# A change to a kernel

A Trainium2 kernel in raw Bass. Each change is traced through the code before it is run; then its result is given, and at the end why.

## The inputs

From the reference program:

~~~python
D_MODEL = 1024
BATCH = 1
SEQ = 512
DEPTH = 2
DEC_BATCH = 1
DEC_SEQ = 32
PAST_LEN = 128
CHUNK = 64
Q_BLOCK = 128
HEAD_DIM = 64
ROPE_THETA = 10000.0
NORM_EPS = 1e-6
A_HEADS = 6
IDX_HEADS = 4
IDX_DIM = 64
TOPK_MAX = 256
B_HEADS = 6
FORGET_BIAS_INIT = 3.0
POOL_WINDOWS = (2, 4, 8, 16)
POOL_GROUPS = 4
POOL_GROUP_DIM = 64
POOL_WIDTH = POOL_GROUPS * POOL_GROUP_DIM
POOL_HIST = max(POOL_WINDOWS) - 1
D_FF = 2816
N_EXPERTS = 8
TOP_K_EXPERTS = 2
D_FF_EXPERT = 1408
N_DENSE = (DEPTH + 1) // 2
N_MOE = DEPTH // 2
IN_SIZES = (A_HEADS * HEAD_DIM, HEAD_DIM, HEAD_DIM, IDX_HEADS * IDX_DIM, IDX_HEADS, IDX_DIM,
            B_HEADS * HEAD_DIM, B_HEADS * HEAD_DIM, B_HEADS * HEAD_DIM, B_HEADS, POOL_WIDTH, 3 * D_MODEL)
IN_SPLITS = tuple(int(v) for v in np.cumsum(IN_SIZES)[:-1])
N_IN = int(sum(IN_SIZES))
kernel_name = 'hybrid_streaming_encoder_step'
~~~

The reference program's inputs, by name, type and shape:

~~~text
x_prompt: float32 [1, 512, 1024]
x_sample: float32 [1, 32, 1024]
cache_a_kvi: float32 [2, 1, 128, 3, 64]
cache_b_kv: float32 [2, 1, 128, 2, 6, 64]
cache_b_logf: float32 [2, 1, 128, 6]
state_c_pool: float32 [2, 1, 15, 256]
c_prompt: float32 [1, 1024]
c_sample: float32 [1, 1024]
ada_w: float32 [2, 1024, 6144]
ada_b: float32 [2, 6144]
norm_mix_g: float32 [2, 1024]
w_in: float32 [2, 1024, 5322]
b_forget: float32 [2, 6]
pool_w: float32 [2, 4, 64, 64]
pool_scale: float32 [2, 256]
w_br_a: float32 [2, 384, 1024]
w_br_b: float32 [2, 384, 1024]
w_br_c: float32 [2, 256, 1024]
w_out: float32 [2, 1024, 1024]
norm_ffn_g: float32 [2, 1024]
ffn_w_gate: float32 [1, 1024, 2816]
ffn_w_up: float32 [1, 1024, 2816]
ffn_w_down: float32 [1, 2816, 1024]
moe_router_w: float32 [1, 1024, 8]
moe_router_b: float32 [1, 8]
moe_w_gate: float32 [1, 8, 1024, 1408]
moe_w_up: float32 [1, 8, 1024, 1408]
moe_w_down: float32 [1, 8, 1408, 1024]
final_norm_g: float32 [1024]
~~~

## The kernel

This version passes the check below. Parts that the changes do not touch are left out, as marked.

~~~python
import numpy as np
import concourse.bass as bass
from concourse import mybir
from concourse.alu_op_type import AluOpType as ALU
from contextlib import ExitStack
FP = mybir.dt.float32
BF = mybir.dt.bfloat16
FR = mybir.dt.float32r
ACT = mybir.ActivationFunctionType
AX = mybir.AxisListType
ds = bass.ds
P = 128
D = 1024
KD = D // P
SEQ, DEC, PAST = 512, 32, 128
NTOK = SEQ + DEC
HALF = NTOK // 2
DEPTH = 2
TILES = SEQ // P + 1
SAMPLE = TILES - 1
HD = 64
AH = BH = 6
IH = 4
CHUNK = 64
K_PROMPT = min(256, SEQ // 4)
K_SAMPLE = min(256, (DEC + PAST) // 4)
NEXP = 8
FEXP = 1408
FLO = 6
FB = FEXP // P
HALVES = 2
TOP = 2
CAP = 176
CH = CAP // 2
MAX_PASS = NEXP + TOP * NTOK // CAP + 1
NWB = 4
NORM_EPS = 1e-6
NEG = -1e30
LOWEST = -3e38
AQ, AK, AV, IQ = 0, 384, 448, 512
IW, IK = 768, 772
BQ, BK, BV = 836, 1220, 1604
BF_, CU, GL = 1988, 1994, 2250
ZW = GL
ZB = 250
ZITER, ZBODY = 3, 3
GITER, GBODY = 3, 4
N_IN = GL + 3 * D
PW = 256
HIST = 15
NSLOT = 4
SLOT = 2048
V_ADAB, V_NMIX, V_NFFN, V_PSC, V_FIN, V_C, V_ROWS = 0, 48, 56, 64, 66, 74, 90
M_SH1, M_SC1, M_G1, M_SH2, M_SC2, M_G2 = 0, 8, 16, 24, 32, 40
KW = [128, 256, 384, 512, PAST + DEC]
ROWS = [P, P, P, P, DEC]
MOFF = [0, 128, 384, 768, 1280]
MTOT = 1440
KEYS = SEQ + PAST + DEC
KCOL = [0, 0, 0, 0, SEQ]
def tok(t):
    return slice(t * P, t * P + ROWS[t])
def keycol(t):
    return slice(t * P, (t + 1) * P) if t < SAMPLE else slice(SEQ + PAST, KEYS)
class Ring:
    def __init__(self):
        self.n = {"begun": 0, "split": 0}
        self.fills, self.last, self.plan = [0] * NSLOT, [None] * NSLOT, {}
    def phase(self, name, iters, dmas, kind="begun", slots=NSLOT):
        n, per, after, own, before = len(dmas), [0] * NSLOT, [], [], []
# ... lines 71 to 85 left out
    def slot(self, name, j):
        return j % self.plan[name][-1]
    def released(self, name, it, j, back):
        return it * self.plan[name][5] + (self.plan[name][1] + j - back + 2)
    def ghost(self):
        self.n["begun"] += 1
    def full(self, name, it, j):
        _, _, fills, per, after, _, _, _, slots = self.plan[name]
        return (it * per[j % slots] + (fills[j % slots] + after[j])) * 16
    def value(self, kind, index):
        return index + 2 if kind == "begun" else index * 2 + 2
    def free(self, name, it, j, late=0):
        kind, first, _, _, _, n, own, before, slots = self.plan[name]
        if j >= slots:
            return [(kind, self.value(kind, it * n + (first + j - slots + late)))]
        out = []
        if own[j] is not None and not (isinstance(it, int) and it == 0):
            out.append((kind, self.value(kind, it * n + (first - own[j]))))
        if before[j] is not None:
            out.append((before[j][0], self.value(*before[j])))
        return out
class Chain:
    def __init__(self, eng, sem):
        self.eng, self.sem, self.base, self.k = eng, sem, 0, 0
    def link(self, ins):
        self.k += 1
        ins.then_inc(self.sem, 1)
        self.eng.wait_ge(self.sem, self.base + self.k)
    def enter(self, it, start, per):
        self.total = self.base + self.k
        self.base, self.k, self.per = (it - start) * per + self.total, 0, per
    def after_loop(self, iters, per):
        self.base, self.k = iters * per + self.total, 0
    def leave(self, iters):
        assert self.k == self.per, (self.k, self.per)
        self.base, self.k = self.total + iters * self.per, 0
def encoder_step(nc, t_in, t_out):
    ring = Ring()
    for L in range(DEPTH):
# ... lines 125 to 134 left out
    with ctx:
# ... lines 136 to 138 left out
        ctx.enter_context(nc.sbuf_tensor("arena", [P, size // 4], FP))
        place = {"next": start}
        def sb(name, shape, dt=FP, over=None):
            n = int(np.prod(shape[1:])) * (2 if dt == BF else 4)
            n += -n % 32
            if over is None:
                at = place["next"]
                place["next"] += n
                assert place["next"] <= start + size, name
            else:
                at, room = place[over]
                assert n <= room, name
            place[name] = (at, n)
            return nc.alloc_sbuf_tensor_at(name, shape, dt, offset=at)
        def sem(name):
            return ctx.enter_context(nc.semaphore(name))
# ... lines 155 to 204 left out
        def over_gates(name, shape, dt):
            place["_piece"] = (g_at["next"], g_at["end"] - g_at["next"])
            t = sb(name, shape, dt, over="_piece")
            g_at["next"] = place[name][0] + place[name][1]
            return t
# ... lines 210 to 218 left out
        xin = z[:, :, 0:D]
# ... lines 220 to 223 left out
        SOFF = [None, 0, 256, 640, 1152]
# ... lines 225 to 264 left out
        ps = ctx.enter_context(nc.psum_tensor("ps", [P, 8, 512], FP))
        def pair(i):
            return ps[:, 2 * i:2 * i + 2, 0:HALF]
        def halves(ap):
            return ap.rearrange("p (a n) -> p a n", a=2)
# ... lines 270 to 296 left out
        sq_ready, ms_ready, v_ready, root_ready = sem("sq_ready"), sem("ms_ready"), sem("v_ready"), sem("root_ready")
        normed, h_ready = sem("normed"), sem("h_ready")
        x_upd = sem("x_upd")
# ... lines 300 to 321 left out
        y_ready, y_evac = sem("y_ready"), sem("y_evac")
        outs_done, y_sent = sem("outs_done"), sem("y_sent")
        act_chain, dve_chain = sem("act_chain"), sem("dve_chain")
        NZ = ZITER * ZBODY * TILES
        NATT = TILES * 2 * AH
        NTM = TILES * 2
        def xu(L, stage):
            base = sum(KD * (1 + HALVES) for l in range(L))
            return base + {"start": 0, "out": KD, "ffn": KD * (1 + HALVES)}[stage]
        fexp_base = [0, HALVES]
        items = [(t, m, h) for t in (SAMPLE, 0, 1, 2, 3) for m in range(2) for h in range(AH)]
        def key_blocks(t):
            if t == SAMPLE:
                return [(0, PAST, "past"), (PAST, DEC, SAMPLE)]
            return [(s * P, P, s) for s in range(t + 1)]
        at_groups = [("past", None)] + [(kind, t) for t in range(TILES) for kind in ("a", "bq", "bk")]
        at_on_act = [kind in ("a", "bk") for kind, _ in at_groups]
        N_AT = len(at_groups)
        N_AT_ACT = sum(at_on_act)
        N_AT_DVE = N_AT - N_AT_ACT
        NPW = 2 * (ZITER * ZBODY + GITER * GBODY)
        def proj_halves(name, it, j):
            kind, L = name
            if kind == "z":
                return it * (2 * ZBODY) + (NPW * L + 2 * j + 1)
            return it * (2 * GBODY) + (NPW * L + 2 * ZITER * ZBODY + 2 * j + 1)
        def proj_parts(name, j):
            if name[0] == "z":
                return wz[:, j, :], slotsR[:, j, 0:KD * ZB], ZB
            return slotsR[:, 3 - j % 2, :], slotsR[:, j % 2, :], 2 * P
        def order(j):
            return 1 - j if j < 2 else j
        def ahead(it, b):
            j = b + 2 - (FB + KD)
            return (it, b + 2) if j < 0 else (it + 1, order(j))
        block = ctx.enter_context(nc.Block())
        @block.sync
        def _(sp):
            sp.dma_start(xin[:, 0:SAMPLE, :], t_in["x_prompt"][0].rearrange("(t p) d -> p t d", p=P)).then_inc(x_loaded, 16)
            sp.dma_start(xin[0:DEC, SAMPLE, :], t_in["x_sample"][0]).then_inc(x_loaded, 16)
            def fill(name, it, j, pieces, late=0):
                for kind, value in ring.free(name, it, j, late):
                    sp.wait_ge(block_begun if kind == "begun" else w_split, value)
                for dst, src in pieces:
                    sp.dma_start(dst, src).then_inc(slot_full[ring.slot(name, j)], 16)
            def cols(j, w, n=NSLOT):
                return slots[:, j % n, 0:KD * w].rearrange("p (k n) -> p k n", k=KD)
            for L in range(DEPTH):
# ... lines 370 to 373 left out
                def ada_fill(it):
                    for j in range(4):
                        fill(("ada", L), it, j, [(cols(j, 256), ada[:, :, ds(it * 1024 + j * 256, 256)])])
                if L == 0:
                    ada_fill(0)
                with sp.Fori(1 if L == 0 else 0, 6) as it:
                    if L == 0:
                        for j in range(4):
                            sp.wait_ge(block_begun, it * 4 + (j - 2))
                            sp.dma_start(cols(j, 256), ada[:, :, ds(it * 1024 + j * 256, 256)]).then_inc(slot_full[j], 16)
                    else:
                        ada_fill(it)
# ... lines 386 to 401 left out
                def ffn_fill(it, e=None, blocks=range(FB + KD)):
                    for j in blocks:
                        slot = slots[:, j % NSLOT, :]
                        if j < FB:
                            gu = slot.rearrange("p (w k n) -> p w k n", w=2, k=KD)
                            if L == 0:
                                srcs = [t_in[n][0].rearrange("(k p) n -> p k n", p=P)[:, :, ds(it * FEXP + j * P, P)]
                                        for n in ("ffn_w_gate", "ffn_w_up")]
                            else:
                                srcs = [t_in[n][0, ds(e, 1)].rearrange("e (k p) n -> p (e k) n", p=P)[:, :, j * P:(j + 1) * P]
                                        for n in ("moe_w_gate", "moe_w_up")]
                            fill(("ffn", L), it, j, [(gu[:, w], srcs[w]) for w in range(2)], late=int(L == 1 and j == NSLOT))
                        else:
                            d0 = (j - FB) * P
                            dst = slot[:, 0:FB * P].rearrange("p (f n) -> p f n", f=FB)
                            if L == 0:
                                src = t_in["ffn_w_down"][0, ds(it * FEXP, FEXP)].rearrange("(f p) n -> p f n", p=P)
                            else:
                                src = t_in["moe_w_down"][0, ds(e, 1)].rearrange("e (f p) n -> p (e f) n", p=P)
                            fill(("ffn", L), it, j, [(dst, src[:, :, d0:d0 + P])])
                if L == 0:
                    for it in range(HALVES):
                        ffn_fill(it)
                else:
                    sp.wait_ge(table_ready, 1)
                    passes = sp.value_load(etab[0:1, MAX_PASS:MAX_PASS + 1], min_val=NEXP, max_val=MAX_PASS - 1)
                    with sp.Fori(0, passes) as it:
                        expert = sp.value_load(etab[0:1, ds(it, 1)], min_val=0, max_val=NEXP - 1)
                        ffn_fill(it, expert)
                    ffn_fill(passes, 0, range(2))
            sp.wait_ge(y_evac, 2 * TILES)
            sp.dma_start(t_out["y_prompt"][0].rearrange("(t p) d -> p t d", p=P), xin[:, 0:SAMPLE, :]).then_inc(y_sent, 16)
            sp.dma_start(t_out["y_sample"][0], xin[0:DEC, SAMPLE, :]).then_inc(y_sent, 16)
            sp.wait_ge(y_sent, 32)
            sp.wait_ge(outs_done, 160 * DEPTH)
        @block.gpsimd
        def _(pool):
            G = nc.gpsimd
            for L in range(DEPTH):
                for r, n, src in ((V_ADAB, 48, t_in["ada_b"][L]), (V_NMIX, 8, t_in["norm_mix_g"][L]),
                                  (V_NFFN, 8, t_in["norm_ffn_g"][L]), (V_PSC, 2, t_in["pool_scale"][L]),
                                  (V_FIN, 8, t_in["final_norm_g"]), (V_C, 8, t_in["c_prompt"][0]),
                                  (V_C + 8, 8, t_in["c_sample"][0])):
                    pool.dma_start(vrow[r:r + n, L, :], src.rearrange("(r n) -> r n", n=P)).then_inc(vrow_loaded, 16)
            for dst, src in ((ident, "c_ident"), (tri, "c_tri")):
                pool.dma_start(dst[:, :], t_in[src]).then_inc(consts_loaded, 16)
            pool.dma_start(cs[:, :, :, :].rearrange("p t a f -> p (t a f)"), t_in["c_rope"]).then_inc(consts_loaded, 16)
            pool.dma_start(bfb[:, :, :].rearrange("p l h -> p (l h)"),
# ... lines 450 to 452 left out
            for L in range(DEPTH):
# ... lines 454 to 459 left out
                def low(name, it, j):
                    high, low_part, w = proj_parts(name, j)
                    raw = slots[:, ring.slot(name, j), 0:KD * w]
                    for half in range(2):
                        c = slice(half * 4 * w, (half + 1) * 4 * w)
                        pool.wait_ge(pw_high, proj_halves(name, it, j) + half)
                        G.tensor_tensor(low_part[:, c], raw[:, c], high[:, c].bitcast(FP), ALU.subtract).then_inc(pw_split, 1)
# ... lines 467 to 475 left out
                    def rows(name):
                        a = t_out[name][L, 0]
                        return a
# ... lines 479 to 495 left out
                with pool.Fori(1, GITER) as it:
                    for j in range(GBODY):
                        low(("gates", L), it, j)
            pool.wait_ge(ot_evac, DEPTH * NTM)
            pool.dma_start(iota[:, :], t_in["c_iota"]).then_inc(iota_loaded, 16)
            pool.wait_ge(table_ready, 1)
# ... lines 502 to 511 left out
        def _(pe):
            mm = nc.tensor.matmul
            def landed(name, it, j):
                pe.wait_ge(slot_full[j % NSLOT], ring.full(name, it, j))
# ... lines 516 to 532 left out
            pe.wait_ge(memsets, 1)
            def norm_sums(n, releases=False):
                for k in range(KD):
                    pe.wait_ge(sq_ready, KD * n + k + 1)
                    for h in range(2):
                        last = mm(ps[:, h, 0:HALF], ones[:, :], sqs[n % 2][:, k, h * HALF:(h + 1) * HALF],
                                  start=(k == 0), stop=(k == KD - 1))
                        if releases and k == h == 0:
                            last.then_inc(block_begun, 1)
                last.then_inc(ms_ready, 1)
            def features(out_pair, lhs, rhs, nk, begins=False, each=None):
                for k in range(nk):
                    if each:
                        each(k)
                    for h in range(2):
                        last = mm(ps[:, 2 * out_pair + h, 0:HALF], lhs(k), rhs(k)[:, h * HALF:(h + 1) * HALF],
                                  start=(k == 0), stop=(k == nk - 1))
                        if begins and k == h == 0:
                            last.then_inc(block_begun, 1)
                return last
            for L in range(DEPTH):
                if L == 0:
                    pe.wait_ge(csil_ready, 1)
                else:
                    pe.wait_ge(x_upd, xu(L - 1, "ffn"))
                with pe.Fori(0, 6) as it:
                    for j in range(4):
                        landed(("ada", L), it, j)
                        w = slots[:, j, :].rearrange("p (k n) -> p k n", k=KD)
                        for k in range(KD):
                            last = mm(ps[0:2, j, 0:256], csil[:, k, :], w[:, k, :], start=(k == 0), stop=(k == KD - 1))
                            if k == 0:
                                last.then_inc(block_begun, 1)
                        last.then_inc(ada_row, 1)
                        for i in ([j - 1] if j else []) + ([3] if j == 3 else []):
                            pe.wait_ge(ada_copied, it * 4 + (24 * L + i + 1))
                            for f in range(2):
                                last = mm(ps[:, 7, ds(it * 16 + (i * 4 + f * 2), 2)], mrow[:, i, f * P:(f + 1) * P],
                                          ident[0:2, 0:2], start=True, stop=True)
                            last.then_inc(ada_done, 1)
                norm_sums(2 * L)
                pe.wait_ge(hl_ready, KD * (L + 1))
                with pe.Fori(0, ZITER) as it:
                    for j in range(ZBODY):
                        wh, wl, _ = proj_parts(("z", L), j)
                        for t in range(TILES):
                            g = j * TILES + t
                            if g >= TILES - 1:
                                pe.wait_ge(z_evac, it * (ZBODY * TILES) + (NZ * L + g - TILES + 2))
                            for k in range(KD):
                                if t == 0 and k % 4 == 0:
                                    pe.wait_ge(pw_split, proj_halves(("z", L), it, j) + k // 4)
                                for i, (h, w) in enumerate(((hH, wh), (hH, wl), (hL, wh))):
# ... lines 586 to 714 left out
                def transposes(j):
                    t, m, h = items[j]
                    pe.wait_ge(p_ready, base + j + 1)
                    if j >= 2:
                        pe.wait_ge(pt_evac, base + j - 1)
                    r = ROWS[t]
                    for b, (c0, kr, _) in enumerate(key_blocks(t)):
                        last = nc.tensor.transpose(ps[0:kr, 3 + j % 2, b * P:b * P + r],
                                                   probs[j % 2][0:r, c0:c0 + kr], ident[0:r, 0:r])
                        if b == len(key_blocks(t)) - 1:
                            last.then_inc(pt_ready, 1)
                        yield
# ... lines 727 to 799 left out
                with pe.Fori(0, 2) as it:
                    pe.wait_ge(m_ready, KD * (L + 1))
                    for j in range(2):
                        landed(("out", L), it, j)
                        w = slots[:, j, :].rearrange("p (k n) -> p k n", k=KD)
                        for f in range(2):
                            g = 2 * j + f
                            if g == 3:
                                pe.wait_ge(x_upd, it * 4 + (xu(L, "start") + 1))
                            last = features(g, lambda k: w[:, k, f * P:(f + 1) * P], lambda k: gT[:, k, :], KD, f == 0)
                            last.then_inc(r_ready, 1)
                    pe.wait_ge(x_upd, it * 4 + (xu(L, "start") + 3))
                pe.wait_ge(x_upd, xu(L, "out"))
                norm_sums(2 * L + 1, releases=True)
                pe.wait_ge(h_ready, KD * (2 * L + 2))
                if L == 1:
# ... lines 816 to 855 left out
                    U = 2 * (FB + KD)
                    w0 = HALVES * U
                    def gather(n):
                        pe.wait_ge(pick_ready, n + 1)
                        for k in range(KD):
                            b = 4 + k % 2
                            if k == 0:
                                pe.wait_ge(x_upd, (n - 1) * KD + xu(L, "out") if not isinstance(n, int) else xu(L, "out"))
                            if k >= 2:
                                pe.wait_ge(gath_evac, n * KD + (k - 1))
# ... lines 866 to 875 left out
                    with pe.Fori(0, passes) as it:
                        def unit(bank, j, w, nk, rhs, first, final):
                            u = 2 * j + w
                            pe.wait_ge(w_split, it * U + (w0 + 2 * order(j) + w + 1))
                            for k in range(nk):
                                a, b = first and k == 0, final and k == nk - 1
                                parts = [(0, 2 * CAP), (1, CAP)]
                                for part, n in parts[::-1] if b else parts:
                                    last = mm(ps[:, bank, 0:n], wE[u % NWB][:, part, k * P:(k + 1) * P],
                                              rhs(k).rearrange("p a n -> p (a n)")[:, 0:n],
                                              start=a and part == 0, stop=b and part == 0)
                            last.then_inc(unit_done[0], 1)
# ... lines 888 to 897 left out
                        def to_tokens(d):
                            pe.wait_ge(yc_ready, it * KD + (d + 1))
                            if d >= 2:
                                pe.wait_ge(y_split, it * KD + (d - 1))
                            for c in range(2):
                                last = nc.tensor.transpose(ps[0:CH, 2 + d % 2, c * P:(c + 1) * P],
                                                           yT[:, d % 2, c * CH:(c + 1) * CH], ident[:, :])
                            last.then_inc(ytok_ready, 1)
                        def scatter(d):
# ... lines 907 to 911 left out
                            if d >= 2:
                                pe.wait_ge(x_upd, it * KD + (xu(L, "out") + d - 1))
                            for h in range(2):
                                i = 0
# ... lines 916 to 935 left out
                def split_product(out_pair, buf, nk, rhs, first, last_part, each=None):
                    for k in range(nk):
                        if each:
                            each(k)
                        for h in range(2):
                            c = slice(h * HALF, (h + 1) * HALF)
                            for i, (a, b) in enumerate(((0, 0), (0, 1), (1, 0))):
                                last = mm(ps[:, 2 * out_pair + h, 0:HALF], wR[:, buf, a, k * P:(k + 1) * P], rhs(k, b)[:, c],
                                          start=(first and k == 0 and i == 0), stop=(last_part and k == nk - 1 and i == 2))
                    last.then_inc(unit_done[buf], 1)
                with pe.Fori(0, HALVES) as it:
                    n0 = fexp_base[L]
                    units = 2 * (FB + KD)
                    def unit_split(j, w):
                        pe.wait_ge(w_split, it * units + (n0 * units + 2 * j + w + 1))
                    for f in range(FB):
                        q = 2 * (f % 2)
                        if f < 2:
                            pe.wait_ge(x_upd, it * KD + (xu(L, "out") - (1 if f == 0 else 0)))
                        else:
                            pe.wait_ge(sg_ready, it * FB + (n0 * FB + f - 1))
                        unit_split(f, 0)
                        split_product(q, 0, KD, lambda k, b: hR[:, b, k, :], True, True)
                        if f == 0:
                            pe.wait_ge(x_upd, it * KD + xu(L, "out"))
                        if f >= 2:
                            pe.wait_ge(hid_ready, it * FB + (n0 * FB + f - 1))
                        unit_split(f, 1)
                        split_product(q + 1, 1, KD, lambda k, b: hR[:, b, k, :], True, True)
                    for d in range(KD):
                        if d < 2:
                            pe.wait_ge(hid_ready, it * FB + (n0 * FB + FB - 1))
                        elif d >= 4:
                            pe.wait_ge(x_upd, it * KD + (xu(L, "out") + d - 3))
                        def hid_there(k):
                            if d == 0 and k == FB - FLO - 1:
                                pe.wait_ge(hid_ready, it * FB + (n0 * FB + FB))
# ... lines 973 to 975 left out
                        split_product((d + 2) % 4, 1, FB - FLO, lambda k, b: hidR[:, b, FLO + k, :], False, True, hid_there)
            pe.wait_ge(x_upd, passes * KD + xu(DEPTH - 1, "out"))
            norm_sums(2 * DEPTH)
            pe.wait_ge(h_ready, KD * (2 * DEPTH + 1))
            for t in range(TILES):
                for g in range(2):
                    i = 2 * t + g
                    if i >= 8:
                        pe.wait_ge(y_evac, i - 7)
                    for q in range(4):
                        last = nc.tensor.transpose(ps[0:ROWS[t], i % 8, q * P:(q + 1) * P], hT[:, 4 * g + q, tok(t)],
# ... lines 987 to 989 left out
        def _(act):
            ch = Chain(act, act_chain)
            A = nc.scalar.activation
# ... lines 993 to 995 left out
                    A(xT[:, 4 * g:4 * g + 4, tok(t)],
                      ps[:, (2 * t + g) % 8, :].rearrange("p (q n) -> p q n", q=4)[:, :, 0:ROWS[t]], ACT.Copy)\
                        .then_inc(xt_evac, 1)
            act.wait_ge(vt_evac, 1)
            A(csil[:, :, :], vecT[:, 0, V_C:V_C + 16].rearrange("p (s k) -> p k s", s=2), ACT.Silu).then_inc(csil_ready, 1)
            def squares(n, x_there):
                for k in range(KD):
                    if x_there is not None:
                        act.wait_ge(x_upd, x_there + k + 1)
                    elif k == 0:
                        act.wait_ge(xt_evac, 10)
                    A(sqs[n % 2][:, k, :], xT[:, k, :], ACT.Square).then_inc(sq_ready, 1)
            def norm(n, gain, shift, stage_mod, split=False):
                act.wait_ge(v_ready, n + 1)
                A(oT[:, 1, :], oT[:, 0, :], ACT.Sqrt).then_inc(root_ready, 1)
                if stage_mod:
                    act.wait_ge(mod_ready, stage_mod)
                for k in range(KD):
                    act.wait_ge(normed, KD * n + k + 1)
                    for s, c in ((0, slice(0, SEQ)), (1, slice(SEQ, NTOK))):
                        if shift is None:
                            last = A(hT[:, k, c], hT[:, k, c], ACT.Copy, scale=gain(k, s))
                        else:
                            last = A(hT[:, k, c], hT[:, k, c], ACT.Identity, scale=gain(k, s), bias=shift(k, s))
                    last.then_inc(h_ready, 1)
                    if split:
                        act.wait_ge(h_ready, KD * n + k + 1)
                        A(hH[:, k, :], hT[:, k, :], ACT.Copy).then_inc(hh_ready, 1)
                        if k == 1:
                            proj_high(("z", n // 2), 0, 0)
            for L in range(DEPTH):
                def proj_high(name, it, j):
                    high, _, w = proj_parts(name, j)
                    raw = slots[:, ring.slot(name, j), 0:KD * w]
                    act.wait_ge(slot_full[ring.slot(name, j)], ring.full(name, it, j))
                    act.wait_ge(block_begun, ring.released(name, it, j, ZBODY if name[0] == "z" else 2))
                    for half in range(2):
                        c = slice(half * 4 * w, (half + 1) * 4 * w)
                        A(high[:, c], raw[:, c], ACT.Copy).then_inc(pw_high, 1)
                squares(2 * L, xu(L - 1, "ffn") - KD if L else None)
                with act.Fori(0, 6) as it:
                    for j in range(4):
                        act.wait_ge(ada_row, it * 4 + (24 * L + j + 1))
                        A(mrow[:, j, :], ps[0:2, j, 0:256], ACT.Copy).then_inc(ada_copied, 1)
                norm(2 * L, lambda k, s: scl[:, 0, k, s:s + 1],
                     lambda k, s: mod[:, M_SH1 + k, s:s + 1], L + 1, split=True)
                def z_blocks(it):
                    for j in range(ZBODY):
                        for t in range(TILES):
                            act.wait_ge(z_ready, it * (ZBODY * TILES) + (NZ * L + j * TILES + t + 1))
                            A(z[0:ROWS[t], t, ds(it * (ZBODY * ZB) + j * ZB, ZB)], ps[0:ROWS[t], t, 0:ZB], ACT.Copy)\
                                .then_inc(z_evac, 1)
                            if t == 0:
# ... lines 1049 to 1076 left out
                def gate_blocks(it):
                    for g in range(2 * GBODY):
                        if g % 2 == 0:
                            j = g // 2
                            if j + 1 < GBODY:
                                proj_high(("gates", L), it, j + 1)
                            elif not isinstance(it, int):
                                proj_high(("gates", L), it + 1, 0)
                        act.wait_ge(g_ready, it * 8 + (24 * L + g + 1))
                        A(gT[:, ds(it * 8 + g, 1), :].rearrange("p e (a n) -> p (e a) n", a=2), pair(g % 4), ACT.Sigmoid)\
                            .then_inc(g_evac, 1)
# ... lines 1088 to 1102 left out
                def ot_copy(j):
                    t, m, h = items[j]
                    tm = j // AH
                    act.wait_ge(ot_ready, NTM * L + tm + 1)
                    A(oT[:, 3 * m:3 * m + 3, tok(t)],
                      ps[:, 7, 0:384].rearrange("p (q n) -> p q n", q=3)[:, :, 0:ROWS[t]], ACT.Copy).then_inc(ot_evac, 1)
# ... lines 1109 to 1111 left out
                    tm = i // AH
                    act.wait_ge(mx_ready, base + i + 1)
                    if i >= 2:
                        act.wait_ge(pt_ready, base + i - 1)
                    if h == 0 and tm >= 2:
                        act.wait_ge(o_evac, NTM * L + tm - 1)
                    A(probs[i % 2][0:r, 0:w], ps[0:r, i % 3, 0:w], ACT.Exp, bias=nmax[0:r, i % 12:i % 12 + 1],
                      accum_out=rsum[0:r, tm % 2, h:h + 1]).then_inc(p_ready, 1)
                    if i >= 5 and (i - 5) % AH == AH - 1:
                        ot_copy(i - 5)
                ot_copy(NATT - 1)
                squares(2 * L + 1, xu(L, "start"))
                norm(2 * L + 1, lambda k, s: scl[:, 1, k, s:s + 1],
                     lambda k, s: mod[:, M_SH2 + k, s:s + 1], 0)
                if L == 1:
                    act.wait_ge(rexp_in, 1)
                    A(rt[5], rt[5], ACT.Exp).then_inc(rexp_out, 1)
                    for i in range(2 * TILES):
                        t, g = i // 2, i % 2
                        act.wait_ge(ht_ready, i + 1)
                        if t == SAMPLE:
                            act.wait_ge(tokpad, 1)
                        A(hTok[0:ROWS[t], 0, t, g * 512:(g + 1) * 512], ps[0:ROWS[t], i % 4, :], ACT.Copy)\
                            .then_inc(htok_high, 1)
                    act.wait_ge(gt_ready, 1)
                    A(rowT[:, 0:SEQ], ps[0:NEXP, 6, :], ACT.Copy)
                    A(rowT[:, SEQ:NTOK], ps[0:NEXP, 7, 0:DEC], ACT.Copy).then_inc(gt_evac, 1)
                    for e in range(NEXP):
                        act.wait_ge(gb_ready, e + 1)
# ... lines 1141 to 1144 left out
                    U = 2 * (FB + KD)
                    w0, done0 = HALVES * U, HALVES * (FB + KD)
                    def gathered(n):
                        for k in range(KD):
                            act.wait_ge(gath_ready, n * KD + (k + 1))
                            A(hg[:, k, :, :], ps[:, 4 + k % 2, 0:2 * CAP].rearrange("p (a n) -> p a n", a=2), ACT.Copy)\
                                .then_inc(gath_evac, 1)
                        act.wait_ge(gc_ready, n + 1)
                        A(gcomp, ps[:, 6, 0:CAP], ACT.Copy).then_inc(gc_evac, 1)
                    def high(n, j, w):
                        u = 2 * j + w
                        if w == 0:
                            act.wait_ge(slot_full[j % NSLOT], ring.full(("ffn", L), n, j))
                        if j >= 2:
                            act.wait_ge(unit_done[0], n * U + (done0 + u - NWB + 1))
                        elif not isinstance(n, int):
                            act.wait_ge(unit_done[0], n * U + (done0 + w + 1 - (2 if j == 0 else 4)))
                        size = KD * P if j < FB else (FLO if w == 0 else FB - FLO) * P
                        c0 = w * (KD * P if j < FB else FLO * P)
                        A(wE[u % NWB][:, 0, 0:size], slots[:, j % NSLOT, c0:c0 + size], ACT.Copy).then_inc(w_high, 1)
# ... lines 1165 to 1167 left out
                    with act.Fori(0, passes) as it:
                        def gate_half(f):
                            act.wait_ge(unit_done[0], it * U + (done0 + 2 * f + 1))
                            if f >= 2:
                                act.wait_ge(sg_ready, it * FB + (2 * FB + f - 1))
                            A(gsum[f % 2], ps[:, f % 2, CAP:2 * CAP], ACT.Copy).then_inc(g_half, 1)
                        def up_half(f):
                            act.wait_ge(unit_done[0], it * U + (done0 + 2 * f + 2))
                            if f >= 1:
                                act.wait_ge(hid_ready32, it * FB + f)
                            A(usum, ps[:, 2 + f % 2, CAP:2 * CAP], ACT.Copy).then_inc(u_half, 1)
                        def y_half_part(d):
                            act.wait_ge(unit_done[0], it * U + (done0 + 2 * (FB + d) + 2))
                            if d >= 2:
                                act.wait_ge(ytok_ready, it * KD + (d - 1))
                            A(yT[:, d % 2, :], ps[:, d % 2, CAP:2 * CAP], ACT.Copy).then_inc(y_half, 1)
                        def silu(f):
                            act.wait_ge(gsum_ready, it * FB + (f + 1))
                            if f >= 2:
                                act.wait_ge(hid_ready32, it * FB + (f - 1))
                            A(sge[f % 2], gsum[f % 2], ACT.Silu).then_inc(sg_ready, 1)
                        def hid_high_part(f):
                            act.wait_ge(hid_ready32, it * FB + (f + 1))
                            A(hidE[:, f, 0, :], hide[f % 2], ACT.Copy).then_inc(hid_high, 1)
                        def y_high_part(d):
                            act.wait_ge(ytok_ready, it * KD + (d + 1))
                            if d >= 2:
                                act.wait_ge(sc_ready, it * KD + (d - 1))
                            A(yR[:, d % 2, 0, :, :], ps[0:CH, 2 + d % 2, 0:2 * P].rearrange("p (c n) -> p c n", c=2),
                              ACT.Copy).then_inc(y_high, 1)
# ... lines 1198 to 1218 left out
                with act.Fori(0, HALVES) as it:
                    n0 = fexp_base[L]
                    nb = FB + KD
                    def high(j, w):
                        if w == 0:
                            act.wait_ge(slot_full[j % NSLOT], ring.full(("ffn", L), it, j))
                        if j:
                            act.wait_ge(unit_done[w], it * nb + (n0 * nb + j))
                        else:
                            act.wait_ge(x_upd, it * KD + xu(L, "out"))
                        n = KD * P if j < FB else (FLO if w == 0 else FB - FLO) * P
                        c0 = w * (KD * P if j < FB else FLO * P)
                        A(wR[:, w, 0, 0:n], slots[:, j % NSLOT, c0:c0 + n], ACT.Copy).then_inc(w_high, 1)
                    def silu(f):
                        act.wait_ge(unit_done[0], it * nb + (n0 * nb + f + 1))
                        if f >= 2:
                            act.wait_ge(hid_ready, it * FB + (n0 * FB + f - 1))
                        A(halves(sg[f % 2]), pair(2 * (f % 2)), ACT.Silu).then_inc(sg_ready, 1)
                    for j in range(FB + KD):
                        high(j, 0)
                        if 1 <= j <= FB:
                            silu(j - 1)
                        high(j, 1)
            squares(2 * DEPTH, passes * KD + (xu(DEPTH - 1, "out") - KD))
            norm(2 * DEPTH, lambda k, s: vecT[:, 0, V_FIN + k:V_FIN + k + 1], None, 0)
            for i in range(2 * TILES):
                t, g = i // 2, i % 2
                act.wait_ge(y_ready, i + 1)
                A(xin[0:ROWS[t], t, g * 512:(g + 1) * 512], ps[0:ROWS[t], i % 8, :], ACT.Copy).then_inc(y_evac, 1)
        @block.vector
        def _(dve):
            ch = Chain(dve, dve_chain)
            V = nc.vector
            V.memset(ones[:, :], 1.0).then_inc(memsets, 1)
            ch.link(V.memset(amask[:, 0:P], 0.0))
            ch.link(V.memset(amask[0:HD, HD:P], NEG))
            ch.link(V.memset(logf[:, :, :], 0.0))
# ... lines 1256 to 1258 left out
            ch.link(V.tensor_scalar(cmask[:, :], score[:, 0:P], NEG, None, ALU.mult))
            ch.link(V.tensor_tensor(sel[:, :], ident[:, 0:BH], ident[:, 32:32 + BH], ALU.add))
            ch.link(V.tensor_tensor(sel[:, :], sel[:, :], ident[:, 64:64 + BH], ALU.add))
            V.tensor_copy(identb[:, :], ident[:, :]).then_inc(identb_ready, 1)
            dve.wait_ge(vt_ready, 1)
            V.tensor_copy(vecT[:, :, :], ps[:, 0:2, 0:V_ROWS]).then_inc(vt_evac, 1)
            def stats(n):
                v, s, r, t = (oT[:, i, :] for i in range(4))
                dve.wait_ge(ms_ready, n + 1)
                V.tensor_scalar(halves(v), pair(0), 1.0 / D, NORM_EPS, ALU.mult, ALU.add).then_inc(v_ready, 1)
                dve.wait_ge(root_ready, n + 1)
                ch.link(V.reciprocal(r, s))
                ch.link(V.tensor_tensor(t, r, r, ALU.mult))
                ch.link(V.tensor_tensor(t, t, v, ALU.mult))
                ch.link(V.tensor_scalar(t, t, -0.5, 1.5, ALU.mult, ALU.add))
                ch.link(V.tensor_tensor(r, r, t, ALU.mult))
                for k in range(KD):
                    V.tensor_tensor(hT[:, k, :], xT[:, k, :], r, ALU.mult).then_inc(normed, 1)
            for L in range(DEPTH):
                dve.wait_ge(ada_done, 24 * (L + 1))
                bias = vecT[:, L, V_ADAB:V_ADAB + 48].unsqueeze(2).to_broadcast([P, 48, 2])
                ch.link(V.tensor_tensor(mod[:, :, :], ps[:, 7, 0:96].rearrange("p (b s) -> p b s", s=2), bias, ALU.add))
                for i, (sc0, g0) in enumerate(((M_SC1, V_NMIX), (M_SC2, V_NFFN))):
                    gain = vecT[:, L, g0:g0 + KD].unsqueeze(2).to_broadcast([P, KD, 2])
                    last = V.scalar_tensor_tensor(scl[:, i], mod[:, sc0:sc0 + KD, :], 1.0, gain, ALU.add, ALU.mult)
                last.then_inc(mod_ready, 1)
                stats(2 * L)
                for k in range(KD):
                    dve.wait_ge(hh_ready, KD * L + k + 1)
                    V.tensor_tensor(hL[:, k, :], hT[:, k, :], hH[:, k, :].bitcast(FP), ALU.subtract).then_inc(hl_ready, 1)
                tmpf = oT[:, :, :].rearrange("p k n -> p (k n)")
                ropes = [6 * L]
                def rope(c0, nh):
                    for a, b, r in ((0, SAMPLE, P), (SAMPLE, TILES, DEC)):
                        n = b - a
                        v = z[0:r, a:b, c0:c0 + nh * HD].rearrange("p t (h u f) -> p t h u f", h=nh, u=2)
                        x1, x2 = v[:, :, :, 0, :], v[:, :, :, 1, :]
                        cos = cs[0:r, a:b, 0, :].unsqueeze(2).to_broadcast([r, n, nh, 32])
                        sin = cs[0:r, a:b, 1, :].unsqueeze(2).to_broadcast([r, n, nh, 32])
# ... lines 1298 to 1441 left out
                        def blk(i):
                            return gT[:, ds(it * 4 + (i * KD + d), 1), :].rearrange("p e n -> p (e n)")
# ... lines 1444 to 1451 left out
                def residual(pr, k, gate):
                    for s, hh, a, b in ((0, 0, 0, HALF), (0, 1, HALF, SEQ), (1, 1, SEQ, NTOK)):
                        x = xT[:, k, a:b]
                        last = V.scalar_tensor_tensor(x, ps[:, 2 * pr + hh, a - hh * HALF:b - hh * HALF],
                                                      mod[:, gate + k, s:s + 1], x, ALU.mult, ALU.add)
                    last.then_inc(x_upd, 1)
                for d in range(KD):
                    dve.wait_ge(r_ready, KD * L + d + 1)
                    residual(d % 4, d, M_G1)
                dve.wait_ge(x_upd, xu(L, "out"))
                stats(2 * L + 1)
                dve.wait_ge(outs_done, 160 * (L + 1))
# ... lines 1464 to 1468 left out
                if L == 1:
                    lg, eq, gt, rk, pre, ex, ga, c2 = rt
                    V.memset(hTok[:, :, SAMPLE, :].bitcast(FP), 0.0).then_inc(tokpad, 1)
                    dve.wait_ge(rl_ready, 1)
                    ch.link(V.memset(lg, 0.0))
# ... lines 1474 to 1532 left out
                    U = 2 * (FB + KD)
                    w0, done0 = HALVES * U, HALVES * (FB + KD)
                    def select(n, e):
                        V.tensor_copy(gcol, ga[:, :, ds(e, 1)].rearrange("p t e -> p (t e)"))
                        ch.link(V.tensor_scalar(rcol, rowno[:, :, ds(e, 1)].rearrange("p t e -> p (t e)"),
                                                cpass[:, ds(n, 1)], None, ALU.add))
                        for t in range(TILES):
                            last = V.tensor_scalar(pick[:, t, :], iota[:, 0:CAP], rcol[:, t:t + 1], None, ALU.is_equal)
                        last.then_inc(pick_ready, 1)
# ... lines 1542 to 1545 left out
                    def low(n, j, w):
                        u = 2 * j + w
                        dve.wait_ge(w_high, n * U + (w0 + 2 * order(j) + w + 1))
                        size = KD * P if j < FB else (FLO if w == 0 else FB - FLO) * P
                        c0 = w * (KD * P if j < FB else FLO * P)
                        V.tensor_tensor(wE[u % NWB][:, 1, 0:size], slots[:, j % NSLOT, c0:c0 + size],
                                        wE[u % NWB][:, 0, 0:size].bitcast(FP), ALU.subtract).then_inc(w_split, 1)
                    for j, w in ((1, 0), (1, 1), (0, 0), (0, 1)):
                        low(0, j, w)
                    with dve.Fori(0, passes) as it:
# ... lines 1556 to 1558 left out
                        def gate_sum(f):
                            dve.wait_ge(g_half, it * FB + (f + 1))
                            V.tensor_tensor(gsum[f % 2], ps[:, f % 2, 0:CAP], gsum[f % 2], ALU.add).then_inc(gsum_ready, 1)
                        def hidden(f):
                            dve.wait_ge(u_half, it * FB + (f + 1))
                            V.tensor_tensor(usum, ps[:, 2 + f % 2, 0:CAP], usum, ALU.add).then_inc(usum_ready, 1)
                            dve.wait_ge(usum_ready, it * FB + (f + 1))
                            dve.wait_ge(e_gated, it * FB + (f + 1))
                            if f >= 2:
                                dve.wait_ge(hid_ready, it * FB + (2 * FB + f - 1))
                            V.tensor_tensor(hide[f % 2], usum, sge[f % 2], ALU.mult).then_inc(hid_ready32, 1)
                        def y_sum(d):
                            dve.wait_ge(y_half, it * KD + (d + 1))
                            V.tensor_tensor(yT[:, d % 2, :], ps[:, d % 2, 0:CAP], yT[:, d % 2, :], ALU.add).then_inc(yc_ready, 1)
                        def y_low(d):
                            dve.wait_ge(y_high, it * KD + (d + 1))
                            V.tensor_tensor(yR[:, d % 2, 1, :, :], ps[0:CH, 2 + d % 2, 0:2 * P].rearrange("p (c n) -> p c n", c=2),
                                            yR[:, d % 2, 0, :, :].bitcast(FP), ALU.subtract).then_inc(y_split, 1)
                        def add_out(d):
                            dve.wait_ge(sc_ready, it * KD + (d + 1))
                            dve.wait_ge(x_upd, it * KD + (xu(L, "out") + d))
                            residual(2 + d % 2, d, M_G2)
                        for b in range(FB + KD):
# ... lines 1582 to 1608 left out
                with dve.Fori(0, HALVES) as it:
# ... lines 1610 to 1613 left out
                    def low(j, w):
                        dve.wait_ge(w_high, it * units + (n0 * units + 2 * j + w + 1))
                        n = KD * P if j < FB else (FLO if w == 0 else FB - FLO) * P
                        c0 = w * (KD * P if j < FB else FLO * P)
                        V.tensor_tensor(wR[:, w, 1, 0:n], slots[:, j % NSLOT, c0:c0 + n], wR[:, w, 0, 0:n].bitcast(FP),
                                        ALU.subtract).then_inc(w_split, 1)
                    def hidden(f):
                        dve.wait_ge(sg_ready, it * FB + (n0 * FB + f + 1))
                        dve.wait_ge(unit_done[1], it * nb + (n0 * nb + f + 1))
                        ch.link(V.tensor_tensor(halves(hidf), pair(2 * (f % 2) + 1), halves(sg[f % 2]), ALU.mult))
                        ch.link(V.tensor_copy(hidR[:, 0, f, :], hidf))
                        V.tensor_tensor(hidR[:, 1, f, :], hidf, hidR[:, 0, f, :].bitcast(FP), ALU.subtract)\
                            .then_inc(hid_ready, 1)
                        dve.wait_ge(hid_ready, it * FB + (n0 * FB + f + 1))
                    for j in range(FB + KD):
# ... lines 1629 to 1633 left out
                        if d >= 0:
                            dve.wait_ge(unit_done[1], it * nb + (n0 * nb + FB + d + 1))
                            dve.wait_ge(x_upd, it * KD + (xu(L, "out") + d))
                            residual((d + 2) % 4, d, M_G2)
                    dve.wait_ge(unit_done[1], it * nb + (n0 * nb + FB + KD))
# ... lines 1639 to 1644 left out
INPUTS = ["x_prompt", "x_sample", "cache_a_kvi", "cache_b_kv", "cache_b_logf", "state_c_pool", "c_prompt", "c_sample",
# ... lines 1646 to 1648 left out
OUTPUTS = [("y_prompt", (1, SEQ, D)), ("y_sample", (1, DEC, D)),
# ... lines 1650 to 1678 left out
def kernel(**inputs):
# ... lines 1680 to 1682 left out
    arrays, t_in, t_out = {}, {}, {}
    consts = constants()
    for name in INPUTS + list(consts):
        a = np.ascontiguousarray(consts[name] if name in consts else inputs[name])
        arrays["in_" + name] = a
        t_in[name] = nc.dram_tensor("in_" + name, a.shape, FP, kind="ExternalInput").ap()
    for name, shape in OUTPUTS:
        t_out[name] = nc.dram_tensor("out_" + name, shape, FP, kind="ExternalOutput").ap()
# ... lines 1691 to 1694 left out
~~~

## The check

Each version is built for the chip and then run in the instruction-level simulator with its race detector on. The run must end, and the outputs must be finite and agree with the reference within bounds. A version can fail by a data race, a semaphore race, a deadlock, NaN or inf, wrong values, a read of memory that it has not written, or a refusal by the build. The simulator fills memory that was never written with NaN and refuses most reads of bytes that still belong to an earlier tile. The race detector takes semaphore waits and drains, with what follows from them, as order. Queue order serves between TensorE's matmuls and transposes, except in the row-tile case below; on another engine it does not order a compute instruction's write after an earlier compute instruction's read, whatever the distance. It also counts as data races, when nothing orders them, two engines on one PSUM bank and 32-partition quadrant, reads included; two matmuls from different row tiles of one tiling mode into one bank and quadrant; and two Pool instructions in which different Q7 cores both read or both write the same 16 partitions, the cores being counted from each operand's start partition. A wait on an engine's compute instruction covers its earlier compute instructions. Most reads of SBUF or PSUM bytes last written under another tensor's name are refused, padding included.

## Change 1, to the kernel above

~~~diff
--- before.py
+++ after.py
@@ -30,7 +30,7 @@
 FB = FEXP // P
 HALVES = 2
 TOP = 2
-CAP = 176
+CAP = 160
 CH = CAP // 2
 MAX_PASS = NEXP + TOP * NTOK // CAP + 1
 NWB = 4
@@ -429,10 +429,11 @@
                         expert = sp.value_load(etab[0:1, ds(it, 1)], min_val=0, max_val=NEXP - 1)
                         ffn_fill(it, expert)
                     ffn_fill(passes, 0, range(2))
-            sp.wait_ge(y_evac, 2 * TILES)
-            sp.dma_start(t_out["y_prompt"][0].rearrange("(t p) d -> p t d", p=P), xin[:, 0:SAMPLE, :]).then_inc(y_sent, 16)
-            sp.dma_start(t_out["y_sample"][0], xin[0:DEC, SAMPLE, :]).then_inc(y_sent, 16)
-            sp.wait_ge(y_sent, 32)
+            for t in range(TILES):
+                sp.wait_ge(y_evac, 2 * t + 2)
+                dst = t_out["y_prompt"][0, t * P:(t + 1) * P] if t < SAMPLE else t_out["y_sample"][0]
+                sp.dma_start(dst, xin[0:ROWS[t], t, :]).then_inc(y_sent, 16)
+            sp.wait_ge(y_sent, 16 * TILES)
             sp.wait_ge(outs_done, 160 * DEPTH)
         @block.gpsimd
         def _(pool):
@@ -551,10 +552,12 @@
                             last.then_inc(block_begun, 1)
                 return last
             for L in range(DEPTH):
+                if L:
+                    pe.wait_ge(x_upd, xu(L - 1, "ffn"))
+                norm_sums(2 * L)
                 if L == 0:
                     pe.wait_ge(csil_ready, 1)
-                else:
-                    pe.wait_ge(x_upd, xu(L - 1, "ffn"))
+                pe.wait_ge(v_ready, 2 * L + 1)
                 with pe.Fori(0, 6) as it:
                     for j in range(4):
                         landed(("ada", L), it, j)
@@ -570,7 +573,6 @@
                                 last = mm(ps[:, 7, ds(it * 16 + (i * 4 + f * 2), 2)], mrow[:, i, f * P:(f + 1) * P],
                                           ident[0:2, 0:2], start=True, stop=True)
                             last.then_inc(ada_done, 1)
-                norm_sums(2 * L)
                 pe.wait_ge(hl_ready, KD * (L + 1))
                 with pe.Fori(0, ZITER) as it:
                     for j in range(ZBODY):
@@ -1005,9 +1007,10 @@
                     elif k == 0:
                         act.wait_ge(xt_evac, 10)
                     A(sqs[n % 2][:, k, :], xT[:, k, :], ACT.Square).then_inc(sq_ready, 1)
-            def norm(n, gain, shift, stage_mod, split=False):
+            def root(n):
                 act.wait_ge(v_ready, n + 1)
                 A(oT[:, 1, :], oT[:, 0, :], ACT.Sqrt).then_inc(root_ready, 1)
+            def norm(n, gain, shift, stage_mod, split=False):
                 if stage_mod:
                     act.wait_ge(mod_ready, stage_mod)
                 for k in range(KD):
@@ -1033,6 +1036,7 @@
                         c = slice(half * 4 * w, (half + 1) * 4 * w)
                         A(high[:, c], raw[:, c], ACT.Copy).then_inc(pw_high, 1)
                 squares(2 * L, xu(L - 1, "ffn") - KD if L else None)
+                root(2 * L)
                 with act.Fori(0, 6) as it:
                     for j in range(4):
                         act.wait_ge(ada_row, it * 4 + (24 * L + j + 1))
@@ -1121,6 +1125,7 @@
                         ot_copy(i - 5)
                 ot_copy(NATT - 1)
                 squares(2 * L + 1, xu(L, "start"))
+                root(2 * L + 1)
                 norm(2 * L + 1, lambda k, s: scl[:, 1, k, s:s + 1],
                      lambda k, s: mod[:, M_SH2 + k, s:s + 1], 0)
                 if L == 1:
@@ -1240,6 +1245,7 @@
                             silu(j - 1)
                         high(j, 1)
             squares(2 * DEPTH, passes * KD + (xu(DEPTH - 1, "out") - KD))
+            root(2 * DEPTH)
             norm(2 * DEPTH, lambda k, s: vecT[:, 0, V_FIN + k:V_FIN + k + 1], None, 0)
             for i in range(2 * TILES):
                 t, g = i // 2, i % 2
@@ -1268,13 +1274,13 @@
                 V.tensor_scalar(halves(v), pair(0), 1.0 / D, NORM_EPS, ALU.mult, ALU.add).then_inc(v_ready, 1)
                 dve.wait_ge(root_ready, n + 1)
                 ch.link(V.reciprocal(r, s))
-                ch.link(V.tensor_tensor(t, r, r, ALU.mult))
+                ch.link(V.scalar_tensor_tensor(t, r, -0.5, r, ALU.mult, ALU.mult))
                 ch.link(V.tensor_tensor(t, t, v, ALU.mult))
-                ch.link(V.tensor_scalar(t, t, -0.5, 1.5, ALU.mult, ALU.add))
-                ch.link(V.tensor_tensor(r, r, t, ALU.mult))
+                ch.link(V.scalar_tensor_tensor(r, t, 1.5, r, ALU.add, ALU.mult))
                 for k in range(KD):
                     V.tensor_tensor(hT[:, k, :], xT[:, k, :], r, ALU.mult).then_inc(normed, 1)
             for L in range(DEPTH):
+                stats(2 * L)
                 dve.wait_ge(ada_done, 24 * (L + 1))
                 bias = vecT[:, L, V_ADAB:V_ADAB + 48].unsqueeze(2).to_broadcast([P, 48, 2])
                 ch.link(V.tensor_tensor(mod[:, :, :], ps[:, 7, 0:96].rearrange("p (b s) -> p b s", s=2), bias, ALU.add))
@@ -1282,7 +1288,6 @@
                     gain = vecT[:, L, g0:g0 + KD].unsqueeze(2).to_broadcast([P, KD, 2])
                     last = V.scalar_tensor_tensor(scl[:, i], mod[:, sc0:sc0 + KD, :], 1.0, gain, ALU.add, ALU.mult)
                 last.then_inc(mod_ready, 1)
-                stats(2 * L)
                 for k in range(KD):
                     dve.wait_ge(hh_ready, KD * L + k + 1)
                     V.tensor_tensor(hL[:, k, :], hT[:, k, :], hH[:, k, :].bitcast(FP), ALU.subtract).then_inc(hl_ready, 1)
~~~

### Trace

1. The hunks in order.
- `CAP` 176 → 160: `CH` becomes 80, and the expert PSUM widths change.
- SP tail: five per-tile output DMAs from `xin`, on `y_evac` and `y_sent`.
- PE loop head: `norm_sums(2 * L)` (banks 0 and 1) moves ahead of the ada loop, with a new wait on `v_ready`.
- The old `norm_sums(2 * L)` is removed.
- ACT: `root(n)` is split from `norm` (`oT[:, 0:2]`, `v_ready`, `root_ready`).
- `root(0)` and `root(2)` come before the ada copies. `root(1)`, `root(3)` and `root(4)` directly precede `norm`.
- DVE: the Newton step drops from five links to four.
- `stats(2 * L)` moves ahead of the `ada_done` wait (`oT`, `hT`, banks 0 and 1).

2. CAP. 1088 // 160 = 6, so `MAX_PASS` = 8 + 6 + 1 = 15. Before, 1088 // 176 = 6 gave the same value, so `etab` keeps its size. `2 * CAP` = 320 ≤ 512 columns, and `CH` = 80 ≤ 128 partitions. The passes are at most the sum over experts of max(1, ceil(n_e/160)), below 8 + 6.8, so at most 14 = `max_val`. The table code, the middle of `gather` and `scatter`, and `constants` are left out.

3. Output DMAs. ACT copy i writes `xin[0:ROWS[t], t, g*512:...]` with t = i // 2 and increments `y_evac`.
- Tile 0 waits for 2, tile 2 for 6 and tile 4 for 10. Each value covers both halves of the tile, and ACT is the only incrementer.
- Later copies write other tiles.
- Five DMAs × 16 = 80 = `16 * TILES`, which is the only wait, at the full count.

4. Newton algebra. The links give t = −0.5·r·r, then t = t·v, then r = (t + 1.5)·r, which equals the old r·(1.5 − 0.5·r²·v). All operands are fp32 SBUF from partition 0 with immediate scalars, and each is linked. The `Chain` count is generated, so one link fewer stays consistent.

5. Deadlock at L = 0?
- PE `norm_sums(0)` needs `sq_ready` 1..8. ACT reaches `squares(0)` after `vt_evac` ≥ 1, the Silu and `xt_evac` ≥ 10.
- DVE increments `vt_evac` before `stats(0)`.
- The chain then runs `ms_ready` 1 → `v_ready` 1 → `root(0)` and the PE ada loop → `ada_row` → ACT copies → `ada_done` 24 → DVE `mod`.
- ACT `norm` waits `mod_ready` and then `normed`.

No cycle forms. At L = 1 the values are `sq_ready` 17..24, `ms_ready` 3 and `v_ready` 3 = 2·1 + 1, matching stats 0, 1, 2.

6. Banks 0 and 1 at L = 0. Does `norm_sums(0)` collide with earlier readers?
- DVE's `tensor_copy(vecT, ps[:, 0:2, 0:V_ROWS])` increments `vt_evac`. ACT waits on it before the squares, and PE waits `sq_ready` ≥ 1.
- ACT's `xT` evacuations precede square 0 behind `xt_evac` ≥ 10.
- The ada matmuls into `ps[0:2, j, 0:256]` follow DVE's read of `pair(0)` through `pe.wait_ge(v_ready, 2 * L + 1)`.
- ACT's reads of those banks follow `ada_row`.

7. Banks 0 and 1 at L = 1. `xu(0, "ffn")` = 24. `residual((d + 2) % 4, …)` reads pair 0 at d = 2 and 6, which are increments 19 and 23 in the second half, below 24. ACT's Silu on `pair(0)` is covered by DVE's `sg_ready` wait ahead of those residuals.

8. Waits lost by moving `norm_sums`. The z matmuls write banks 0 to 4 after `hl_ready` ≥ 8(L+1). That follows `hh_ready`, which ACT issues after its last `mrow` copy, so the ada readers of banks 0 to 3 are done. DVE's read of bank 7 precedes its own `hl_ready` increments. This call has `releases=False`, so `block_begun` counts are unchanged.

9. `stats(0)` writing `oT` and `hT`. Earlier use of these bytes is in left-out lines. The printed writes follow `ms_ready` 1 and therefore all of ACT's start-up work. The read of `xT` is covered by `xt_evac` ≥ 10 → `sq_ready` → `ms_ready`.

10. `stats(2)` now follows the layer-0 FFN directly on DVE. Do its writes overtake earlier readers?
- `ms_ready` ≥ 3 implies PE waited `x_upd` ≥ 24, DVE's last residual. By the check's rule that covers all earlier DVE instructions, reads included.
- That residual waited `unit_done[1]` ≥ its last value, which is the last `split_product`, covering PE's reads of `hR`, `wR` and `hidR`.
- ACT's `high` and `silu` precede `squares(2)`, whose `sq_ready` 24 PE awaited.

The layer-0 work of PE, ACT and DVE is ordered before the writes.

11. Could `hT` or `oT` alias something live during the ada loop? Previously `stats` ran after all of ada. Now its writes to `oT[:, 0:4]` and `hT` are unordered against ada.
- The ada loop touches `slots`, `mrow`, `csil`, `ident` and PSUM. The SP fill of `slots` already ran freely under ring waits.
- `csil` is written once and read at both layers, while `hT` and `oT` are rewritten in layer 0, so it cannot share their bytes. The same holds for `ident` and `vecT`.
- `mrow` is rewritten each layer and could be placed with `over=`. Its allocation is among the left-out lines and is not guessed at.
- `sqs[0]` is read by `norm_sums` before `ms_ready`, which precedes every write of `stats`.

12. ACT neighbours.
- `root(n)` reads `oT[:, 0]` after `v_ready` ≥ n + 1.
- Its write of `oT[:, 1]` follows DVE's earlier `reciprocal(r, s)`, which precedes that increment.
- Earlier ACT writes of `oT` in `ot_copy` precede squares that PE waited on, which lead to `ms_ready` and `v_ready`.
- `norm` loses only the root lines, and each of its three call sites has a `root` before it with the same n.

13. DVE neighbours. The eight `hT` multiplies are now followed by the `ada_done` wait and the `mod` and `scl` writes.
- Does `mod` at L = 1 overwrite what the residuals read? `ada_done` 48 follows PE's wait on `x_upd` ≥ 24.
- ACT's reads of `scl` and `mod` in `norm(1)` precede `sq_ready` 24, which PE now waits on before ada.
- ACT `norm` waits `mod_ready` ≥ L + 1 before using `scl`.
- `hL` reads `hT` after `hh_ready`.

14. Semaphore races. `v_ready` gains a second waiter, with one incrementer in DVE order. It cannot pass 2L + 1 before ada, because `ms_ready` 2L + 2 comes from PE later.

15. Weighing. The printed lines show no unordered access, miscount or illegal operand. The riskiest new access is the ada matmul into banks 0 and 1 after DVE's read of `pair(0)`, closed by `pe.wait_ge(v_ready, 2 * L + 1)`. The remaining doubts are the placement of `mrow` and any CAP-dependent left-out code. The forecast is a pass.

Verdict before the run: it passes the check (chance of passing: 80 in 100).

### Result

The version passed the check.

## Why change 1 passed

A near version failed with a data race:

~~~text
PsumBankConflict: PSUM bank conflict (core 0): PE WRITE(ps) and the earlier DVE READ(ps) both use PSUM bank 0, partitions 0-31, and nothing orders them: the earlier instruction is DVE instruction #697 and engine PE is only synchronized with DVE instructions through #696.
[cut]
~~~

From that version to this one:

~~~diff
--- before.py
+++ after.py
@@ -553,9 +553,9 @@
                 return last
             for L in range(DEPTH):
+                if L:
+                    pe.wait_ge(x_upd, xu(L - 1, "ffn"))
                 norm_sums(2 * L)
                 if L == 0:
                     pe.wait_ge(csil_ready, 1)
-                else:
-                    pe.wait_ge(x_upd, xu(L - 1, "ffn"))
                 pe.wait_ge(v_ready, 2 * L + 1)
                 with pe.Fori(0, 6) as it:
~~~

The weakest place is `norm_sums(2 * L)` at L = 1, which now writes banks 0 and 1 right after the layer-0 FFN. Its own first wait, `sq_ready` 17, follows `squares`, whose first wait is only `x_upd` ≥ 24 − 8 + 1 = 17. PE's last printed FFN wait on `x_upd` is 8 + 8 + 7 − 3 = 20. DVE's `residual((d + 2) % 4, d, M_G2)` reads pair 0 at d = 2 (increment 19, covered) and d = 6 (increment 23, not covered by either wait).

`pe.wait_ge(x_upd, xu(L - 1, "ffn"))`, value 24, placed ahead of `norm_sums`, closes the gap. In the original kernel that wait preceded the ada loop, and `norm_sums` came later still.

The near version left the wait after `norm_sums`. Its message names a PE write and an unordered DVE read, #697, on bank 0, partitions 0-31. That read is likely the first instruction of the d = 6 residual; the message does not name it, and part of that DVE loop is left out.

The rule, from the message and the Trainium skill's "PSUM — Partial Sum Buffer": two engines on one bank and quadrant need a semaphore between them, or a chip can raise `PSUM_COLLISION` and readers can get wrong data. Neither version on a chip: not run.

The trace in hindsight. Step 7 decided it: pair 0 is read at increments 19 and 23, both below 24. It did not quote the wait that carries 24, and step 15 ranked the `v_ready` wait first; removing that wait is not run, while the near version failed on the `x_upd` wait's position.

Step 11 is false in part: "its writes to `oT[:, 0:4]` and `hT` are unordered against ada". The write of `oT[:, 0]` increments `v_ready`, which PE awaits before ada.

Steps 2, 9 and 11 rested on left-out lines, as did step 10 for the d = 7 residual. The pass settles the `mrow` placement and the `CAP` doubts for the simulator with these inputs.

To carry over. When a matmul group moves earlier on PE, find the last reader of each PSUM bank it writes and check that a wait reaching that reader's increment stands before the group's first matmul. A wait left at the old position no longer covers it.
